# A change to a kernel

A Trainium2 kernel in Tile. Each change is traced through the code before it is run; then its result is given, and at the end why.

## The inputs

From the reference program:

~~~python
D_MODEL = 1024
BATCH = 1
SEQ = 256
DEPTH = 1
EPS = 1e-6
NEG_INF = -1e30
DN_HEADS = 4
DN_DK = 128
DN_DV = 128
DN_KEY_W = DN_HEADS * DN_DK
DN_VAL_W = DN_HEADS * DN_DV
DN_CONV = 4
DN_CHUNK = 64
N_DIR = 2
DA_GROUPS = ((128, 1), (512, 4), (2048, 16))
DA_HEADS = 4
DA_HD = 128
DA_W = len(DA_GROUPS) * DA_HEADS * DA_HD
RP_BUCKETS = 32
RP_MAX_DIST = 1024
PEER_HEADS = 8
PEER_NKEYS = 128
PEER_QDIM = 256
PEER_TOPK = 16
PEER_EXPERTS = PEER_NKEYS * PEER_NKEYS
PEER_TOKEN_BLOCK = 128
IN_WIDTHS = (DN_KEY_W, DN_KEY_W, DN_VAL_W, DN_VAL_W, N_DIR * DN_HEADS, N_DIR * DN_HEADS,
             DA_W, DA_W, DA_W, D_MODEL, D_MODEL)
DEPTH_2 = 2
N_MIXERS = 2
N_NSA_LAYERS = (DEPTH_2 + 1) // 2
N_HGRN_LAYERS = DEPTH_2 // 2
NSA_HEADS = 16
NSA_KV_GROUPS = 4
NSA_GROUP_SIZE = NSA_HEADS // NSA_KV_GROUPS
NSA_HEAD_DIM = D_MODEL // NSA_HEADS
NSA_Q_DIM = NSA_HEADS * NSA_HEAD_DIM
NSA_KV_DIM = NSA_KV_GROUPS * NSA_HEAD_DIM
CMP_BLOCK = 32
CMP_STRIDE = 16
SEL_BLOCK = 64
def setup_inputs(seed=0):
    out = dict(first_inputs(seed))
    for name, value in second_inputs(seed + 1).items():
        if name != "x":
            out[name + "_2"] = value
    return out
def setup_inputs(seed=0):
    import zlib
    import numpy as np
    out = dict(_drawn_inputs(seed))
    spreads = {}
    factors = {'dn_out_norm': 3.255,
     'ada_b_2': 3.428,
     'norm_g_2': 6.272,
     'nsa_q_gain_2': 8.0,
     'nsa_k_gain_2': 8.0,
     'nsa_cmp_pe_2': 8.0,
     'hgrn_lower_bounds_2': 8.0,
     'hgrn_out_gain_2': 8.0}
    for name, (base, spread) in spreads.items():
        noise = np.random.default_rng([zlib.crc32(name.encode()), seed]).standard_normal(out[name].shape)
        drawn = base * np.exp(spread * noise) if base else spread * noise
        out[name] = jnp.asarray(drawn.astype(out[name].dtype))
    for name, factor in factors.items():
        out[name] = (out[name] * factor).astype(out[name].dtype)
    return out
~~~

## The kernel

This version passes the check below. Parts that the changes do not touch are left out, as marked.

~~~python
import math
from contextlib import ExitStack
import numpy as np
import concourse.bass as bass
import concourse.tile as tile
from concourse import mybir
from concourse.bass import ds
F32 = mybir.dt.float32
F32R = mybir.dt.float32r
BF16 = mybir.dt.bfloat16
U32 = mybir.dt.uint32
I32 = mybir.dt.int32
AF = mybir.ActivationFunctionType
ALU = mybir.AluOpType
AX = mybir.AxisListType
PSUM = bass.MemoryType.PSUM
DRAM = bass.MemoryType.DRAM
P = 128
T = 256
D = 1024
KC = 8
EPS = 1e-6
NEG = -1e30
# ... lines 24 to 29 stand in the diff
                    ("ada_b", 96), ("qg", 1), ("kg", 3), ("pe", 32), ("lbnd", 16), ("hog", 1), ("c", 8)):
        pos[name] = (off, off + n)
        off += n
    return pos, off
COLS, NCOLS = _layout()
CONST = {n: i * P + (i > 3) * 2 for i, n in enumerate(
    ("ident", "blk", "tris", "iota", "tri0", "tri1", "neg0", "neg1"))}
NCONST = 4 * P + 2
def body(tc, A, out, stop=None, start=None):
    nc = tc.nc
    pe, dve, act, pool, sp = nc.tensor, nc.vector, nc.scalar, nc.gpsimd, nc.sync
    top = ExitStack()
    cst = top.enter_context(tc.tile_pool(name="cst", bufs=1))
    psa = top.enter_context(tc.tile_pool(name="psa", bufs=4, space=PSUM))
    drm = top.enter_context(tc.tile_pool(name="drm", bufs=1, space=DRAM))
    def pa(shape, name="pa"):
        return psa.tile(shape, F32, name=name, tag="pa")
    PB = {}
    def open_pb(n):
        PB["es"] = ExitStack()
        PB["b"] = PB["es"].enter_context(tc.tile_pool(name="psb", bufs=n, space=PSUM))
        PB["x"] = PB["es"].enter_context(tc.tile_pool(name="psx", bufs=4 - n, space=PSUM)) if n < 4 else None
    def pb(shape, name="pb"):
        return PB["b"].tile(shape, F32, name=name, tag="pb")
    XP = ExitStack()
    def open_x(again=False):
        return XP.enter_context(tc.tile_pool(name="xp" + "2" * again, bufs=1, side="right")).tile([P, 2, D], F32, name="x")
# ... lines 57 to 64 left out
    def load_masks(pool_, n, after):
        cu[0] = pool_.tile([P, n, P], mybir.dt.uint8, name="cu")
        with tc.tile_pool(name="cut", bufs=1) as cp:
# ... lines 68 to 76 left out
    def col(name, i=0, n=None):
        o = COLS[name][0] + i
        return cols[:, o:o + (1 if n is None else n)]
    ident, iota = C("ident"), C("iota")
    half = [cf[:, NCONST - 2 + i:NCONST - 1 + i] for i in range(2)]
    ones_r = cst.tile([P, P], F32R, name="ones_r")
    act.activation(ones_r, ident, AF.Copy, scale=0.0, bias=1.0)
    ones = ones_r.bitcast(F32)
# ... lines 85 to 90 left out
    ST = {"es": ExitStack()}
    def stream_pool(nraw, nsplit):
        ST["p"] = ST["es"].enter_context(tc.tile_pool(name="st", bufs=1))
        ST["raw"], ST["sp"] = nraw, nsplit
    def load(src, after=None, name="w"):
        w = ST["p"].tile([P, 1024], F32, name=name, tag="w", bufs=ST["raw"])
        if after is not None:
            pool.tensor_copy(w[:, 0:1], after)
        sp.dma_start(w, src)
        return w
    def split(w, n=1024, lo=None, of=None):
        if of and type(of[0]) is not type(w):
            wh, wl = [of[0].tile([P, n], F32R, name=of[1] + i, tag=of[1], bufs=2) for i in "hl"]
        elif of:
            wh, wl = of
        else:
            wh, wl = [ST["p"].tile([P, 1024], F32R, name="w" + i, tag="w" + i, bufs=ST["sp"]) for i in "hl"]
        act.copy(wh[:, :n], w[:, :n])
        (lo or dve).tensor_sub(wl[:, :n], w[:, :n], wh[:, :n].bitcast(F32))
        return wh, wl
    def stream(src, lo=None):
        return split(src() if callable(src) else load(src), lo=lo)
    def r3(ap, a):
        return ap.rearrange("p (a b) -> p a b", a=a)
    def mm3(ps, lh, ll, rh, rl, first, last):
        pe.matmul(ps, lh, rh, start=first, stop=False)
        pe.matmul(ps, lh, rl, start=False, stop=False)
        pe.matmul(ps, ll, rh, start=False, stop=last)
    def proj_c(ps, wh, wl, xh, xl, nk=KC):
        for k in range(nk):
            pe.matmul(ps, wh[:, k], xh[:, k], start=k == 0, stop=False)
            pe.matmul(ps, wh[:, k], xl[:, k], start=False, stop=False)
        for k in range(nk):
            pe.matmul(ps, wl[:, k], xh[:, k], start=False, stop=k == nk - 1)
    def proj_pair(ps, srcs, xh, xl, lo=(None, None), first=False):
        if not first:
            for j in range(2):
                wh, wl = stream(srcs[j], lo[j])
                proj_c(ps[:, j], r3(wh, 8), r3(wl, 8), xh, xl)
            return
        ws = [[r3(w, 8) for w in (srcs[j] if type(srcs[j]) is tuple else stream(srcs[j], lo[j]))] for j in range(2)]
        for k in range(KC):
            for j in range(2):
                for i in range(2):
                    pe.matmul(ps[:, j], ws[j][i][:, k], xh[:, k], start=i + j + k == 0, stop=False)
        for k in range(KC):
            for j in range(2):
                pe.matmul(ps[:, j], ws[j][0][:, k], xl[:, k], start=False, stop=j + k == KC)
    def rsqrt(pool_, v, n, tag, outs=None):
# ... lines 140 to 142 left out
        dve.tensor_scalar(s, v.bitcast(U32), 1, None, op0=ALU.logical_shift_right)
# ... lines 144 to 151 left out
    RD = D ** -0.5
    def sums(pool_, n, name):
        ss = pool_.tile([P, 2, n + 1], F32, name=name, bufs=1)
        pool.memset(ss[:, :, n:n + 1], EPS)
        return ss
    def rstd(pool_, ss, tag, out=None):
        v = pool_.tile([P, 2], F32, name="ssv", tag=tag + "v", bufs=1)
        dve.tensor_reduce(v, ss, axis=AX.X, op=ALU.add)
        return rsqrt(pool_, v, 2, tag, out is not None and (out,))
    def chunk_t(pool_, src, n, ss, dst, copy=None):
        for b in range(2 if ss is not None else 0):
            sq = pool_.tile([P, T], F32, name="sq", tag="csq", bufs=1)
            act.activation(sq, src[:, b, n * T:(n + 1) * T], AF.Square, scale=RD, accum_out=ss[:, b, n:n + 1])
        ps = pa([P, 2, T])
        for j in range(2):
            for b in range(2):
                o = (2 * n + j) * P
                pe.transpose(ps[:, j, b * P:(b + 1) * P], src[:, b, o:o + P], ident)
        (copy or dve.tensor_copy)(dst, ps)
    def norm_scale(xt, rs, a_cols, b_cols, xh, xl):
        rb = pa([P, T], "rb")
        for b in range(2):
            pe.matmul(rb[:, b * P:(b + 1) * P], rs[:, b:b + 1].to_broadcast([P, P]), ident, start=True, stop=True)
        for k in range(KC):
            f = xt[k]
            dve.scalar_tensor_tensor(f, f, a_cols[:, k:k + 1], rb, op0=ALU.mult, op1=ALU.mult)
            if b_cols is None:
                act.copy(xh[:, k], f)
                (pool if k % 2 else dve).tensor_sub(xl[:, k], f, xh[:, k].bitcast(F32))
            else:
                c = b_cols[:, k:k + 1]
                act.activation(xh[:, k], f, AF.Identity, bias=c)
                dve.scalar_tensor_tensor(xl[:, k], f, c, xh[:, k].bitcast(F32), op0=ALU.add, op1=ALU.subtract)
    def norm_t(pool_, src, a_cols, b_cols, xh, xl, ready=None, copy=None):
        ss = sums(pool_, 4, "nss") if ready is None else ready
        xt = [pool_.tile([P, 4, T], F32, name="nxt", tag=f"nxt{i}", bufs=1) for i in range(2)]
# ... lines 188 to 194 stand in the diff
        ST["es"].close()
        XP.close()
        PB["es"].close()
        top.close()
    def proj_t(alloc, tiles, xh, xl):
        ps = [alloc([P, T]) for _ in range(2)]
        for i, (wh, _) in enumerate(tiles):
            for b in range(2):
                xs = slice(b * P, (b + 1) * P)
                for k in range(4):
                    w = r3(wh, 4)[:, k]
                    pe.matmul(ps[b], xh[:, 4 * i + k, xs], w, start=i + k == 0, stop=False)
                    pe.matmul(ps[b], xl[:, 4 * i + k, xs], w, start=False, stop=False)
        for i, (_, wl) in enumerate(tiles):
            for b in range(2):
                for k in range(4):
                    pe.matmul(ps[b], xh[:, 4 * i + k, b * P:(b + 1) * P], r3(wl, 4)[:, k], start=False, stop=i + k == 4)
        return ps
    def proj_part(ps, tiles, ks, xh, xl):
        for x_, part in ((xh, 0), (xh, 1), (xl, 0)):
# ... lines 215 to 218 left out
    def proj_small(pool_, src, n, xh, xl, tag):
        w = pool_.tile([P, KC, n], F32, name="wsm", tag=tag + "w", bufs=1)
        sp.dma_start(w, src)
        wh = pool_.tile([P, KC, n], F32R, name="wsh", tag=tag + "wh", bufs=1)
        wl = pool_.tile([P, KC, n], F32R, name="wsl", tag=tag + "wl", bufs=1)
        act.copy(wh, w)
        dve.tensor_sub(wl, w, wh.bitcast(F32))
        ps = pa([n, T])
# ... lines 227 to 229 left out
        ps = pa([P, 2, n])
# ... lines 231 to 248 left out
        dve.tensor_scalar(v, pst, scale, eps, op0=ALU.mult, op1=ALU.add)
# ... lines 250 to 253 left out
        ps = pa([64, T])
# ... lines 255 to 277 left out
    mod = cst.tile([P, 96], F32, name="mod")
    mod_d = drm.tile([4, 3 * D], F32, name="mod_d")
    def ada(pool_, o0, o1, nw, hl_tag, eng, after=None):
        cs = pool_.tile([P, 8], F32, name="cs", tag="cs", bufs=1)
        act.activation(cs, col("c", 0, 8), AF.Tanh, scale=0.5)
        dve.tensor_scalar(cs, cs, 0.5, 0.5, op0=ALU.mult, op1=ALU.add)
        dve.tensor_mul(cs, cs, col("c", 0, 8))
        pend = []
        def column_sums(acc):
            hl = split(acc, 512, pool, (pool_, hl_tag))
            ps = pa([P, 512], "ps_ada")
            for i in range(2):
                pe.matmul(ps, ones_r, hl[i][:, 0:512], start=i == 0, stop=i == 1)
            return ps
        def to_columns(o, ps):
            for j in range(4):
                js = slice(j * P, (j + 1) * P)
                dve.tensor_tensor_reduce(ps[:, js], ps[:, js], ident, 1.0, 0.0, ALU.mult, ALU.add, mod[:, o + j:o + j + 1])
        for o in range(o0, o1, 4):
            acc = pool_.tile([P, 512], F32, name="aacc", tag="aacc", bufs=1)
            for k in range(KC):
                w = pool_.tile([P, 512], F32, name="aw", tag="aw", bufs=nw)
                if after is not None and 2 * (o - o0) + k < nw:
                    pool.tensor_copy(w[:, 0:1], after)
                sp.dma_start(w, A["ada_w"][o * 2 + k])
                if k == 0:
                    eng.tensor_scalar_mul(acc, w, cs[:, 0:1])
                elif eng is pool:
                    pool.tensor_scalar_mul(w, w, cs[:, k:k + 1])
                    pool.tensor_add(acc, acc, w)
                else:
                    dve.scalar_tensor_tensor(acc, w, cs[:, k:k + 1], acc, op0=ALU.mult, op1=ALU.add)
                if k == 4 and pend:
                    to_columns(*pend.pop())
                if k < KC - 1:
                    yield
            pend.append((o, column_sums(acc)))
# ... lines 315 to 325 stand in the diff
        es = ExitStack()
        open_pb(4)
        mx = es.enter_context(tc.tile_pool(name="mx", bufs=1))
        am = es.enter_context(tc.tile_pool(name="am", bufs=1))
        def step(n):
            for _ in range(n):
                next(gen, None)
        cx[0] = mx.tile([P, 4 * P], F32, name="cx")
        def tl(shape, name, tag=None, bufs=1, dt=F32, p_=None):
            return (p_ or mx).tile(shape, dt, name=name, tag=tag or name, bufs=bufs)
        with tc.tile_pool(name="nrm", bufs=1) as np_:
            xh, xl = None, None
            xh = mx.tile([P, KC, T], F32R, name="xh", tag="xh")
            xl = mx.tile([P, KC, T], F32R, name="xl", tag="xl")
            norm_t(np_, x, col("norm_mix", 0, 8), None, xh, xl)
        oah = mx.tile([P, 4, T], F32R, name="oah")
        oal = mx.tile([P, 4, T], F32R, name="oal")
        esd = ExitStack()
        dn = esd.enter_context(tc.tile_pool(name="dn", bufs=1))
        est = ExitStack()
        dq = est.enter_context(tc.tile_pool(name="dq", bufs=1))
        qkv = dq.tile([P, 12, T], F32, name="qkv")
        pst = pb([P, 2, 8], "pstat")
        with tc.tile_pool(name="cv", bufs=1) as cv:
            for c in range(0, 12, 2):
# ... lines 351 to 356 left out
                acc = cv.tile([P, 2, T], F32, name="cacc", tag="cacc", bufs=2)
# ... lines 358 to 393 left out
                if c == 4:
                    ps = pa([P, 80])
                    psg, pss, psl = r3(ps[:, 0:16], 2), r3(ps[:, 16:32], 2), r3(ps[:, 32:64], 4)
# ... lines 397 to 402 left out
                    gc = tl([P, 2, 8], "gc")
# ... lines 404 to 415 left out
                    gen = ada(am, 0, NADA, 3, "ahl", pool, beta[:, 0, 0:1])
# ... lines 417 to 427 left out
        at = esa.enter_context(tc.tile_pool(name="at", bufs=1, side="right"))
# ... lines 429 to 440 left out
        def tmp(name, bufs=2):
# ... lines 442 to 445 left out
        for b in range(2):
            bs = slice(b * P, (b + 1) * P)
            for d in range(2):
# ... lines 449 to 480 left out
                xm, xt = tmp("xm"), tmp("xt")
# ... lines 482 to 522 left out
        sc = esd.enter_context(tc.tile_pool(name="sc", bufs=1))
        od = [sc.tile([P, 4, T], F32, name=f"od{d}") for d in range(2)]
        S = {}
# ... lines 526 to 557 left out
        for hp in range(2):
            qk = at.tile([P, 2, 3, 2, T], F32, name="qk", tag="qk", bufs=1)
            for s in range(2):
                for g_ in range(3):
                    ps = pb([P, 2, T])
                    for j in range(2):
                        wh, wl = stream(A["w_in"][ti])
# ... lines 565 to 610 left out
        at = es.enter_context(tc.tile_pool(name="mg", bufs=1, side="right"))
# ... lines 612 to 614 left out
        for c in range(0, 4, 2):
            ps = pb([P, 2, T])
            for j in range(2):
                wh, wl = stream(A["w_in"][12 + c + j])
# ... lines 619 to 632 left out
        for j in range(KC):
            ps = pb([P, 2, T])
            for i in range(2):
                wh, wl = stream(A["w_in"][ti])
# ... lines 637 to 651 left out
        for _ in gen:
            pass
        esd.close()
        mh = mx.tile([P, KC, T], F32R, name="mh", tag="xh")
        ml = mx.tile([P, KC, T], F32R, name="ml", tag="xl")
        for j in range(KC):
            tg = tgs[j]
            wh, wl = stream(A["w_br"][j])
            wh, wl = r3(wh, 8), r3(wl, 8)
            ps = pa([P, 2, T])
            proj_c(ps[:, 0], wh[:, 0:4], wl[:, 0:4], odh, odl, 4)
            proj_c(ps[:, 1], wh[:, 4:8], wl[:, 4:8], oah, oal, 4)
            dve.scalar_tensor_tensor(tg, tg, 1.0, ps, op0=ALU.add, op1=ALU.mult)
            dve.tensor_add(tg[:, 0], tg[:, 0], tg[:, 1])
            act.mul(mh[:, j], tg[:, 0], 0.5)
            dve.scalar_tensor_tensor(ml[:, j], tg[:, 0], 0.5, mh[:, j].bitcast(F32), op0=ALU.mult, op1=ALU.subtract)
        for n in range(4):
            tiles = [stream(A["w_out"][2 * n + i]) for i in range(2)]
            for b, ps in enumerate(proj_t(pa, tiles, mh, ml)):
                xs = x[:, b, n * T:(n + 1) * T]
                dve.tensor_add(xs, xs, ps)
        es.close()
# ... lines 674 to 680 stand in the diff
        pool.memset(s2[:, 0, :, 2], EPS)
# ... lines 682 to 737 stand in the diff
                                         (2, ALU.logical_shift_right), (3, ALU.bitwise_and))):
                dve.tensor_scalar(ia[:, i], cif, n, None, op0=op)
            dve.tensor_copy(ia[:, 4], cif)
            dve.tensor_copy(fa, ia)
# ... lines 742 to 775 stand in the diff
            for j in range(2):
                for b in range(2):
                    if c % 4 + j == 0:
                        pss[b] = pa([P, 4, P])
                    pe.matmul(pss[b][:, c % 4 + j], qh[:, j, b * P:(b + 1) * P], sk[:, (c + j) % 8], start=True, stop=True)
            if c % 4 == 2:
                for b in range(2):
                    act.copy(sc[b][:, c - 2:c + 2], pss[b])
# ... lines 784 to 927 stand in the diff
        rs = rsqrt(nx, v, 4, "fa")
        for b in range(2):
            (pool.tensor_scalar_mul if b else lambda o, i, s: act.activation(o, i, AF.Copy, scale=s))(
                x[:, b], x[:, b], rs[:, b:b + 1])
        es.close()
        return ut, rs[:, 2:4], esn
    def modulation(pool_, m, tag=""):
        a = pool_.tile([P, 8], F32, name="ma", tag="ma" + tag, bufs=1)
        dve.scalar_tensor_tensor(a, mod[:, 24 * m + 8:24 * m + 16], 1.0, col("norm_g", 8 * m, 8),
                                 op0=ALU.add, op1=ALU.mult)
        return a, mod[:, 24 * m:24 * m + 8]
    def gate_row(gr, m):
        sp.dma_start(gr, mod_d[m:m + 1, 2 * D:3 * D].to_broadcast([P, D]))
    def add_gated(pool_, gr, n, pss, tag):
        for b, ps in enumerate(pss):
            t = pool_.tile([P, T], F32, name="agt", tag=tag, bufs=2)
            dve.tensor_mul(t, ps, gr[:, n * T:(n + 1) * T])
            xs = x[:, b, n * T:(n + 1) * T]
            dve.tensor_add(xs, xs, t)
    def out_raw(src):
        return [load(src[i]) for i in range(4)]
    def out_proj(pool_, src, raws, gr, oh, ol, hook, layer, begun=None):
        tiles = begun[0] if begun else [split(w, lo=pool if i else None) for i, w in enumerate(raws[:2])]
# ... lines 951 to 968 left out
    def router(early, layer):
        pool_ = early
# ... lines 971 to 975 left out
        ps = pa([P, 20])
# ... lines 977 to 980 left out
        ss = sums(pool_, 4, "rss")
        lt = [None]
        def take(pool_, n):
            if n == 0:
                lt[0] = pb([20, T], "lt")
            p_ = early if n == 3 else pool_
            xc = p_.tile([P, 2, T], F32, name="rxc", bufs=1)
            chunk_t(p_, x, n, ss, xc)
            for j in range(2):
                k = 2 * n + j
                pe.matmul(lt[0], wa[:, k], xc[:, j], start=k == 0, stop=k == KC - 1)
        def done():
# ... lines 993 to 1003 left out
    def nsa(pre=None):
        esr, es = ExitStack(), ExitStack()
        rt = esr.enter_context(tc.tile_pool(name="rt", bufs=1))
        np_ = es.enter_context(tc.tile_pool(name="np", bufs=1))
        def tl(shape, name, bufs=1, dt=F32, p_=None):
            return (p_ or np_).tile(shape, dt, name=name, tag=name, bufs=bufs)
        fl = lambda ap: ap.rearrange("p a b -> p (a b)")
        xh, xl = tl([P, KC, T], "xh3", dt=F32R), tl([P, KC, T], "xl3", dt=F32R)
# ... lines 1012 to 1016 left out
        else:
            with tc.tile_pool(name="nrm4", bufs=1) as tp:
# ... lines 1019 to 1021 left out
        np_ = esq.enter_context(tc.tile_pool(name="nq", bufs=1))
# ... lines 1023 to 1025 left out
        ga = tl([P, 2, 48], "ga")
# ... lines 1027 to 1031 left out
        hn = esn.enter_context(tc.tile_pool(name="hn", bufs=1))
# ... lines 1033 to 1044 left out
        def compress():
# ... lines 1046 to 1060 left out
            raw, sq = tl([P, 60], "kraw", p_=hn), tl([P, 60], "ksq", p_=hn)
# ... lines 1062 to 1079 left out
        for c in range(0, 16, 2):
# ... lines 1081 to 1091 left out
            sq = tl([P, 2, T], "hsq", 2, p_=hn)
# ... lines 1093 to 1112 left out
        st, _ = stat_rows(chain)
        spread()
        ps = proj_small(hn, A["nsa_gl"], 48, xh, xl, "gl")
        act.activation(ga, ps, AF.Tanh, scale=0.5)
        dve.tensor_scalar(ga, ga, 0.5, 0.5, op0=ALU.mult, op1=ALU.add)
        take, done = router(rt, 0)
        esn.close()
        ap_ = esq.enter_context(tc.tile_pool(name="nat", bufs=1))
# ... lines 1121 to 1126 left out
        pc = tl([P, 2, 16, 15], "pc", p_=ap_)
# ... lines 1128 to 1131 left out
        for qb in range(2):
            qs = slice(qb * P, (qb + 1) * P)
            nb = 15 if qb else 7
# ... lines 1135 to 1151 left out
        ps = pb([120, 2, T])
# ... lines 1153 to 1157 left out
        def weights_t(j, base):
            h, _ = hd(j, base)
            rows = slice(64 * base, 64 * base + 64)
            pst = [pb([P, 3, P]) for _ in range(2)]
            for qb in range(2):
# ... lines 1163 to 1173 left out
                for s in range(2):
                    act.activation(s_[:, s, :nk], s_[:, s, :nk], AF.Exp, scale=-1.0, bias=m[:, s:s + 1],
                                   accum_out=m[:, 2 + s:3 + s])
# ... lines 1177 to 1188 left out
        def values_of(j, pt):
            po = pa([P, T], "po")
            for step in range(5):
                for base in range(2):
                    h, g_ = hd(j, base)
                    o = po[64 * base:64 * base + 64]
                    vg = lambda kb, s: v[:, kb, s, 64 * g_:64 * g_ + 64]
# ... lines 1196 to 1212 left out
        ap_ = es.enter_context(tc.tile_pool(name="no", bufs=1))
        gr = tl([P, D], "grow", p_=ap_)
# ... lines 1215 to 1219 left out
        load_rest(0, 99, of=4)
# ... lines 1221 to 1224 left out
        load_rest(0, 99, of=5)
    ahead = [[], []]
    def moe_src(layer, n):
        pr, r = divmod(n, 12)
# ... lines 1229 to 1235 left out
    def load_ahead(layer, after=None):
# ... lines 1237 to 1254 left out
    def load_rest(layer, n, after=None, of=3):
        for _ in range(min(n, sum(NMS[:of]) - len(ahead[layer]))):
# ... lines 1257 to 1268 left out
    def moe(layer):
        m_ = 2 * layer + 1
        es = ExitStack()
        mp = es.enter_context(tc.tile_pool(name="mp", bufs=1))
        cur = [mp]
        def tl(shape, name, bufs=1, dt=F32):
            return cur[-1].tile(shape, dt, name=name, tag=name, bufs=bufs)
        fl = lambda ap: ap.rearrange("p a b -> p (a b)")
        a, b_ = modulation(mp, m_)
        gr = mgr[0]
        cur.append(es.enter_context(tc.tile_pool(name="md", bufs=1)))
# ... lines 1280 to 1288 left out
        og, el = tl([P, 2, 4], "og"), tl([P, 2, 4, 4], "el")
# ... lines 1290 to 1302 left out
        ps = pa([P, 2, 16])
        one = ones_r.bitcast(F32)
# ... lines 1305 to 1313 left out
        dve.reduce_max(cnt, ps2, axis=AX.X)
# ... lines 1315 to 1339 left out
        for _ in dispatch(0):
# ... lines 1341 to 1352 left out
        wt = tl([P, 2, 16], "wt")
# ... lines 1354 to 1363 left out
        cur[-1] = esk.enter_context(tc.tile_pool(name="me", bufs=1))
        mload = weights(layer)
        acc = [[pb([P, 512], f"macc{b}{n}") for n in range(2)] for b in range(2)]
# ... lines 1367 to 1442 left out
        for pr in range(8):
# ... lines 1444 to 1523 left out
    def hgrn():
        ep, eq = ExitStack(), ExitStack()
        hx = ep.enter_context(tc.tile_pool(name="hx", bufs=1, side="right"))
# ... lines 1527 to 1531 left out
        two = [split(raws[i], lo=pool, of=(hy, f"hws{i}")) for i in range(2)]
        stream_pool(4, 2)
        esr, es = ExitStack(), ExitStack()
        rt = esr.enter_context(tc.tile_pool(name="rt", bufs=1))
        hp_ = es.enter_context(tc.tile_pool(name="hg", bufs=1))
        def tl(shape, name, bufs=1, dt=F32, p_=None):
            return (p_ or hp_).tile(shape, dt, name=name, tag=name, bufs=bufs)
        fl = lambda ap: ap.rearrange("p a b -> p (a b)")
        xh, xl = tl([P, KC, T], "xh5", dt=F32R), tl([P, KC, T], "xl5", dt=F32R)
# ... lines 1541 to 1543 left out
        proj_pair(ps0, two, xh, xl, first=True)
        eq.close()
        esq = ExitStack()
        hq = esq.enter_context(tc.tile_pool(name="hq", bufs=1))
        load_masks(hq, 7, rsx[:, 0:1])
        q, kx, cum, gt = (tl([P, 8, T], n, p_=hq) for n in ("hq", "hk", "hcum", "hgt"))
# ... lines 1550 to 1587 left out
        at = [tl([P, 8, P], f"hat{b}", p_=hq) for b in range(2)]
# ... lines 1589 to 1595 left out
        for b in range(2):
            bs = slice(b * P, (b + 1) * P)
# ... lines 1598 to 1604 left out
        for i, L in enumerate((1, 2, 4, 8, 16, 32, 64)):
            e = lp.tile([P, 8, T], F32, name="he", tag="he", bufs=2)
            r = lambda t: t.rearrange("p h (n w) -> p (h n) w", w=2 * L)
            nb = 8 * T // (2 * L)
# ... lines 1609 to 1614 left out
            for b in range(2):
                bs = slice(b * P, (b + 1) * P)
# ... lines 1617 to 1621 left out
            if i == 3:
                take, done = router(rt, 1)
# ... lines 1624 to 1639 left out
        ob = esq.enter_context(tc.tile_pool(name="ob", bufs=1))
# ... lines 1641 to 1644 left out
        for c in range(0, 8, 2):
            po = pa([P, 2, T])
            for j in range(2):
                h = c + j
                hs = slice(h * P, (h + 1) * P)
# ... lines 1650 to 1653 left out
            sq = ob.tile([P, 2, T], F32, name="hsq2", tag="hsq2", bufs=2)
# ... lines 1655 to 1664 left out
        tiles = [split(w, lo=pool if i else None) for i, w in enumerate(raws[:2])]
        pp = [pa([P, T]) for _ in range(2)]
# ... lines 1667 to 1676 left out
        oo = es.enter_context(tc.tile_pool(name="oo", bufs=1))
        gr = tl([P, D], "grow", p_=oo)
# ... lines 1679 to 1685 left out
        load_rest(1, 99, of=4)
# ... lines 1687 to 1690 left out
        load_rest(1, 99, of=5)
    if start in (None, "peer", "nsa"):
        stream_pool(4, 2)
    if start is not None:
        with tc.tile_pool(name="lbp", bufs=1) as lbp:
# ... lines 1696 to 1700 left out
    if start == "peer":
        open_pb(4)
        with tc.tile_pool(name="adp", bufs=1) as adp:
# ... lines 1704 to 1712 left out
    if start not in (None, "peer"):
        open_pb(4)
        with tc.tile_pool(name="adp", bufs=1) as adp:
# ... lines 1716 to 1722 left out
    def route(layer):
        with tc.tile_pool(name="rou", bufs=1) as rp:
            take, done = router(rp, layer)
# ... lines 1726 to 1740 left out
        load_rest(0, 99, of=5)
# ... lines 1742 to 1755 left out
        load_rest(1, 99, of=5)
# ... lines 1757 to 1768 left out
    same = a // 64 == b // 64
# ... lines 1770 to 1803 left out
def _pack(I):
# ... lines 1805 to 1815 left out
    parts = {"norm_mix": ck(I["norm_mix"][0]), "norm_ffn": ck(I["norm_ffn"][0]), "conv": conv,
             "onorm": ck(I["dn_out_norm"][0]), "norm_g": ck(I["norm_g_2"].reshape(-1)), "ada_b": ck(I["ada_b_2"].reshape(-1)),
             "qg": dup(I["nsa_q_gain_2"]), "kg": dup(I["nsa_k_gain_2"][0]),
             "pe": pe_, "lbnd": ck(I["hgrn_lower_bounds_2"].reshape(-1)), "hog": ck(I["hgrn_out_gain_2"][0]), "c": ck(I["c_2"][0])}
    v["cols"] = np.concatenate([parts[n] for n in COLS], 1)
    w = I["w_in"][0]
    v["w_ab"] = w[:, 2048:2064].reshape(8, P, 16).transpose(1, 0, 2)
    v["alog"] = np.concatenate([I["dn_a_log"][0].reshape(1, 8), I["dn_dt_bias"][0].reshape(1, 8)], 1)
    c0 = _ctiles(w[:, :2048])
    aq, ak = _ctiles(w[:, 2064:3600]), _ctiles(w[:, 3600:5136])
    av = _ttiles(w[:, 5136:6672])
    gd, ga = _ctiles(w[:, 6672:7696]), _ctiles(w[:, 7696:8720])
    seq = [c0]
    for hp in range(2):
        for t in (aq, ak):
            for g in range(3):
                seq.append(t[4 * g + 2 * hp:4 * g + 2 * hp + 2])
        for g in range(3):
            u = 2 * g + hp
            seq.append(av[2 * u:2 * u + 2])
    for j in range(8):
        seq += [gd[j:j + 1], ga[j:j + 1]]
    v["w_in"] = np.concatenate(seq, 0)
    v["w_br"] = np.concatenate([_ctiles(I["w_branch_dn"][0]), _ctiles(I["w_branch_da"][0])], 2)
# ... lines 1840 to 1847 stand in the diff
    q = w[:, :1024].reshape(D, 2, 2, 4, 64).transpose(0, 1, 3, 2, 4).reshape(D, D)
    kc, vc, ks, vs, kw, vw = (w[:, c:c + 256] for c in cut[:6])
    cv = np.concatenate([kc.reshape(D, 4, 1, 64), vc.reshape(D, 4, 1, 64)], 2).reshape(D, 512)
    v["nsa_c"] = _ctiles(np.concatenate([cv, ks, kw, q], 1))
    v["nsa_v"] = _ttiles(np.concatenate([vs, vw], 1))
    v["nsa_gl"] = w[:, cut[6]:].reshape(8, P, 48).transpose(1, 0, 2)
    w1 = I["nsa_cmp_w1_2"][0].reshape(2, 32, 64, 64)
    v["cmp_w1"] = w1.transpose(0, 2, 1, 3).reshape(P, 32 * 64)
    w2 = I["nsa_cmp_w2_2"][0]
    b2 = np.zeros((P, 2, P), np.float32)
    b2[:64, 0, :64], b2[64:, 0, 64:], b2[:64, 1, 64:], b2[64:, 1, :64] = w2[0], w2[1], w2[0], w2[1]
    v["cmp_w2"] = b2.reshape(P, 2 * P)
    wo = I["nsa_w_out_2"][0].reshape(2, 2, 4, 64, D).transpose(0, 2, 1, 3, 4).reshape(D, D)
    v["nsa_out"] = _ttiles(wo)
    w = I["hgrn_w_in_2"][0]
    v["hg_c"] = _ctiles(np.concatenate([w[:, D:2 * D], w[:, :D], w[:, 3 * D:]], 1))
    v["hg_v"] = _ttiles(w[:, 2 * D:3 * D])
    v["hg_out"] = _ttiles(I["hgrn_w_out_2"][0])
    r = np.concatenate([I["moe_router_group_2"], I["moe_router_expert_2"]], 2)
    v["moe_r"] = r.reshape(2, 8, P, 20).transpose(0, 2, 1, 3)
# ... lines 1868 to 1875 left out
def build(I, stop=None, start=None):
# ... lines 1877 to 1892 left out
~~~

## The check

Each version is built for the chip and then run in the instruction-level simulator with its race detector on. The run must end, and the outputs must be finite and agree with the reference within bounds. A version can fail by a data race, a semaphore race, a deadlock, NaN or inf, wrong values, a read of memory that it has not written, or a refusal by the build. The simulator fills memory that was never written with NaN and refuses most reads of bytes that still belong to an earlier tile. Tile gives a tile its slot at its first write; tiles of one tag take their slots in the order in which the code first writes them, while other ready work may be reordered; a deadlock over slots is found when the kernel is built.

## Change 1, to the kernel above

~~~diff
--- before.py
+++ after.py
@@ -24,6 +24,7 @@
 CAP = 64
 NADA = 24
 NS = (3, 0, 0, 0, 0)
+NG = (8, 9)
 def _layout():
     pos, off = {}, 0
     for name, n in (("norm_mix", 8), ("norm_ffn", 8), ("conv", 48), ("onorm", 1), ("norm_g", 32),
@@ -188,7 +189,9 @@
         for n in range(4):
             chunk_t(pool_, src, n, ss if ready is None else None, xt[n // 2][:, n % 2 * 2:n % 2 * 2 + 2],
                     copy)
-        norm_scale([xt[k // 4][:, k % 4] for k in range(KC)], rstd(pool_, ss, "nr"), a_cols, b_cols, xh, xl)
+        rs = rstd(pool_, ss, "nr")
+        norm_scale([xt[k // 4][:, k % 4] for k in range(KC)], rs, a_cols, b_cols, xh, xl)
+        return rs
     def finish():
         for cs in (slice(0, 512), slice(512, 768), slice(768, D)):
             sp.dma_start(out[:, cs].rearrange("(b p) d -> p b d", b=2), x[:, :, cs])
@@ -315,11 +318,34 @@
             yield
         if pend:
             to_columns(*pend.pop())
+    def ada_pe(pool_, o0, o1):
+        cs = pool_.tile([P, 8], F32, name="cs", tag="cs", bufs=1)
+        act.activation(cs, col("c", 0, 8), AF.Tanh, scale=0.5)
+        dve.tensor_scalar(cs, cs, 0.5, 0.5, op0=ALU.mult, op1=ALU.add)
+        dve.tensor_mul(cs, cs, col("c", 0, 8))
+        for o in range(o0, o1, 16):
+            n = min(4, (o1 - o) // 4)
+            ps = pa([P, 512], "ps_ada")
+            for k in range(KC):
+                for j in range(n):
+                    w = pool_.tile([P, 512], F32, name="aw", tag="aw", bufs=6)
+                    sp.dma_start(w, A["ada_w"][(o + 4 * j) * 2 + k])
+                    pe.matmul(ps[32 * j:32 * j + 1], cs[:, k:k + 1], w, start=k == 0, stop=k == KC - 1)
+                    yield
+            r = pool_.tile([P, 512], F32, name="arow", tag="arow", bufs=1)
+            pc = pa([P, 16], "pc_ada")
+            for j in range(n):
+                act.copy(r[32 * j:32 * j + 1], ps[32 * j:32 * j + 1])
+                for c in range(4):
+                    pe.matmul(pc[:, 4 * j + c:4 * j + c + 1], r[32 * j:32 * j + 1, c * P:(c + 1) * P],
+                              ones[32 * j:32 * j + 1, 0:1], start=True, stop=True)
+            dve.tensor_copy(mod[:, o:o + 4 * n], pc[:, 0:4 * n])
+            yield
     def ada_done(pool_):
         dve.tensor_add(mod, mod, col("ada_b", 0, 96))
         ps = pa([96, P], "ps_mod")
         pe.transpose(ps, mod, ident)
-        mt = pool_.tile([96, P], F32, name="modt", tag="aw", bufs=2)
+        mt = pool_.tile([96, P], F32, name="modt", tag="modt", bufs=1)
         act.copy(mt, ps)
         sp.dma_start(mod_d.rearrange("m (j p) -> (m j) p", p=P), mt)
     def mixers():
@@ -674,7 +700,6 @@
         PB["es"].close()
         open_pb(4)
     def peer():
-        nonlocal x
         es = ExitStack()
         pp = es.enter_context(tc.tile_pool(name="pp", bufs=1))
         s2 = cst.tile([P, 2, 2, 3], F32, name="s2")
@@ -682,56 +707,42 @@
         pool.memset(s2[:, 1, :, 2], 0.0)
         xh = pp.tile([P, KC, T], F32R, name="xh2", tag="xh2", bufs=1)
         xl = pp.tile([P, KC, T], F32R, name="xl2", tag="xl2", bufs=1)
-        i1t = pp.tile([P, T], BF16, name="i1t")
-        i2t = pp.tile([P, T], BF16, name="i2t")
-        gt = [pp.tile([P, T], BF16, name=f"gt{i}") for i in range(3)]
+        xn = pp.tile([P, 2, D], F32, name="xn")
+        gf = pp.tile([P, D], F32, name="gf")
+        sp.dma_start(gf, A["norm_ffn_row"].to_broadcast([P, D]))
         with tc.tile_pool(name="nrm2", bufs=1) as np_:
-            norm_t(np_, x, col("norm_ffn", 0, 8), None, xh, xl)
-        x_d = drm.tile([P, 2 * D], F32, name="x_d")
-        sp.dma_start(x_d, x.rearrange("p b d -> p (b d)"))
-        XP.close()
-        wt = pp.tile([P, 2, P, P], F32, name="wt")
-        ndone = [0, 0]
-        def scratch(b):
-            base, o = wt[:, b, 48:P].rearrange("p e t -> p (e t)"), [0]
-            def take(shape, dt=F32):
-                n = 1
-                for v in shape:
-                    n *= v
-                ap = base[:, o[0]:o[0] + n]
-                o[0] += n
-                if dt is not F32:
-                    ap = ap.bitcast(dt)
-                return ap.rearrange("p (a b) -> p a b", a=shape[0]) if len(shape) == 2 else ap
-            return take
-        take = [scratch(b) for b in range(2)]
-        sc = [take[b]([16, P]) for b in range(2)]
-        qhs = [take[b]([2, T]) for b in range(2)]
+            rs = norm_t(np_, x, col("norm_ffn", 0, 8), None, xh, xl)
+            for b in range(2):
+                dve.scalar_tensor_tensor(xn[:, b], x[:, b], rs[:, b:b + 1], gf, op0=ALU.mult, op1=ALU.mult)
+        sp.dma_start(gf, A["norm_final"].to_broadcast([P, D]))
+        sc = [pp.tile([P, 16, P], F32, name=f"sc{b}") for b in range(2)]
+        ix = [pp.tile([P, P], U32, name=f"ix{b}") for b in range(2)]
+        gt = [pp.tile([P, P], F32, name=f"gt{b}") for b in range(2)]
+        tk = es.enter_context(tc.tile_pool(name="tk", bufs=2))
+        gp = es.enter_context(tc.tile_pool(name="gp", bufs=1))
         def top16(v, i, s):
             dve.max(v[:, 0:8], s)
             dve.max_index(i[:, 0:8], v[:, 0:8], s)
             dve.match_replace(s, v[:, 0:8], s, -3.0e38)
             dve.max(v[:, 8:16], s)
             dve.max_index(i[:, 8:16], v[:, 8:16], s)
-        def topk(b):
-            sv, si, sf = take[b]([16, 16]), take[b]([16, 16], U32), take[b]([16, 16])
-            cv, ci = take[b]([8, 16]), take[b]([8, 16], U32)
-            cands = [take[b]([112]) for _ in range(2)]
-            ia, fa, sel = take[b]([5, P], U32), take[b]([5, P]), take[b]([3, P])
-            eqs = [take[b]([64, 16]) for _ in range(2)]
-            gs, gr = take[b]([2, 8]), take[b]([P])
-            for c in range(16):
-                top16(sv[:, c], si[:, c], sc[b][:, c])
+        def topk(b, u):
+            sv, si, sf = tk.tile([P, 4, 16], F32, name="sv"), tk.tile([P, 4, 16], U32, name="si"), tk.tile([P, 4, 16], F32, name="sf")
+            cv, ci = tk.tile([P, 2, 16], F32, name="cv"), tk.tile([P, 2, 16], U32, name="ci")
+            ia, fa = tk.tile([P, 5, 32], U32, name="ia"), tk.tile([P, 5, 32], F32, name="fa")
+            sel = tk.tile([P, 3, 32], F32, name="sel")
+            for c in range(4):
+                top16(sv[:, c], si[:, c], sc[b][:, 4 * u + c])
                 yield
             dve.tensor_copy(sf, si)
-            for h in range(8):
-                cand = cands[h % 2]
+            for j in range(2):
+                cand = tk.tile([P, 112], F32, name="cand")
                 for o, (a0, a1, nb) in ((0, (0, 4, 16)), (64, (4, 16, 4))):
                     n = a1 - a0
                     dve.tensor_add(cand[:, o:o + n * nb].rearrange("p (a b) -> p a b", a=n),
-                                   sv[:, 2 * h, a0:a1, None].to_broadcast([P, n, nb]),
-                                   sv[:, 2 * h + 1, None, 0:nb].to_broadcast([P, n, nb]))
-                top16(cv[:, h], ci[:, h], cand)
+                                   sv[:, 2 * j, a0:a1, None].to_broadcast([P, n, nb]),
+                                   sv[:, 2 * j + 1, None, 0:nb].to_broadcast([P, n, nb]))
+                top16(cv[:, j], ci[:, j], cand)
                 yield
             cif = ci.rearrange("p a b -> p (a b)")
             for i, (n, op) in enumerate(((4, ALU.logical_shift_right), (15, ALU.bitwise_and),
@@ -742,34 +753,28 @@
             dve.tensor_scalar(fa[:, 4], fa[:, 4], 64.0, None, op0=ALU.is_ge)
             dve.scalar_tensor_tensor(fa[:, 2], fa[:, 2], -12.0, fa[:, 0], op0=ALU.add, op1=ALU.subtract)
             dve.tensor_sub(fa[:, 3], fa[:, 3], fa[:, 1])
-            dve.tensor_mul(fa[:, 2:4], fa[:, 2:4], fa[:, 4:5].to_broadcast([P, 2, P]))
+            dve.tensor_mul(fa[:, 2:4], fa[:, 2:4], fa[:, 4:5].to_broadcast([P, 2, 32]))
             dve.tensor_add(fa[:, 0:2], fa[:, 0:2], fa[:, 2:4])
             yield
             for i in range(2):
-                for h in range(0, 8, 4):
-                    eq = eqs[h // 4]
-                    dve.tensor_tensor(eq, fa[:, i, 16 * h:16 * h + 64, None].to_broadcast([P, 64, 16]),
-                                      iota[:, None, 0:16].to_broadcast([P, 64, 16]), op=ALU.is_equal)
-                    for j in range(4):
-                        dve.tensor_mul(eq[:, 16 * j:16 * j + 16], eq[:, 16 * j:16 * j + 16],
-                                       sf[:, 2 * (h + j) + i, None, :].to_broadcast([P, 16, 16]))
-                    dve.tensor_reduce(sel[:, i, 16 * h:16 * h + 64], eq, axis=AX.X, op=ALU.add)
-                    yield
-            ge = sel[:, 2].rearrange("p (a b) -> p a b", a=8)
-            dve.tensor_tensor(ge, cv, cv[:, :, 0:1].to_broadcast([P, 8, 16]), op=ALU.subtract)
+                eq = tk.tile([P, 32, 16], F32, name="eq")
+                dve.tensor_tensor(eq, fa[:, i, :, None].to_broadcast([P, 32, 16]),
+                                  iota[:, None, 0:16].to_broadcast([P, 32, 16]), op=ALU.is_equal)
+                for j in range(2):
+                    dve.tensor_mul(eq[:, 16 * j:16 * j + 16], eq[:, 16 * j:16 * j + 16],
+                                   sf[:, 2 * j + i, None, :].to_broadcast([P, 16, 16]))
+                dve.tensor_reduce(sel[:, i], eq, axis=AX.X, op=ALU.add)
+                yield
+            us = slice(32 * u, 32 * u + 32)
+            dve.scalar_tensor_tensor(sel[:, 2], sel[:, 0], float(P), sel[:, 1], op0=ALU.mult, op1=ALU.add)
+            dve.tensor_copy(ix[b][:, us], sel[:, 2])
+            ge = gt[b][:, us].rearrange("p (a b) -> p a b", a=2)
+            gs = tk.tile([P, 2, 2], F32, name="gs")
+            dve.tensor_tensor(ge, cv, cv[:, :, 0:1].to_broadcast([P, 2, 16]), op=ALU.subtract)
             act.activation(ge, ge, AF.Exp)
             dve.tensor_reduce(gs[:, 0], ge, axis=AX.X, op=ALU.add)
             dve.reciprocal(gs[:, 1], gs[:, 0])
-            dve.tensor_mul(ge, ge, gs[:, 1, :, None].to_broadcast([P, 8, 16]))
-            ps = pb([P, 3, P])
-            for i in range(3):
-                pe.transpose(ps[:, i], sel[:, i], ident)
-            bs = slice(b * P, (b + 1) * P)
-            for i, o in enumerate((i1t, i2t, gt[0])):
-                act.copy(o[:, bs], ps[:, i])
-            dve.tensor_sub(gr, ps[:, 2], gt[0][:, bs])
-            dve.tensor_copy(gt[1][:, bs], gr)
-            dve.tensor_sub(gt[2][:, bs], gr, gt[1][:, bs])
+            dve.tensor_mul(ge, ge, gs[:, 1, :, None].to_broadcast([P, 2, 16]))
             yield
         pss, late = [None, None], []
         def scores(c, qh, sk):
@@ -784,144 +789,75 @@
         for c in range(0, 16, 2):
             sk = r3(load(A["sk"][c // 8]), 8) if c % 8 == 0 else sk
             ps = pa([P, 2, T])
-            proj_pair(ps, A["wq"][c:c + 2], xh, xl, (None, pool), c == 0)
+            proj_pair(ps, A["wq"][c:c + 2], xh, xl, (pool, pool) if c == 0 else (None, None), c == 0)
             if late:
                 scores(*late.pop())
-            qh = qhs[c // 2 % 2]
+            qh = pp.tile([P, 2, T], F32, name="qh", tag="qh", bufs=2)
             act.copy(qh, ps)
             late.append((c, qh, sk))
         scores(*late.pop())
-        esg = ExitStack()
-        gp = esg.enter_context(tc.tile_pool(name="gp", bufs=1))
-        def up(pr, lo=(None, None)):
-            ps = pa([P, 2, T], "psu")
-            for j in range(2):
-                wh, wl = stream(A["pu"][2 * pr + j], lo[j])
-                proj_c(ps[:, j], r3(wh, 8), r3(wl, 8), xh, xl)
-            psv = ps.rearrange("p e (b t) -> p b e t", b=2)
-            w = wt[:, :, 2 * pr:2 * pr + 2]
-            ndone[0] = 2 * pr + 2
-            full, part = divmod(ndone[1], P)
-            if ndone[1]:
-                ag = gp.tile([P, 2, 2, P], F32, name="ag", tag="ag", bufs=3)
-            if full:
-                act.activation(ag[:, 0:full], psv[:, 0:full], AF.Gelu_apprx_tanh)
-            if part:
-                act.activation(ag[:, full, :, 0:part], psv[:, full, :, 0:part], AF.Gelu_apprx_tanh)
-                act.activation(w[:, full, :, part:], psv[:, full, :, part:], AF.Gelu_apprx_tanh)
-            if full + (part > 0) < 2:
-                act.activation(w[:, full + (part > 0):], psv[:, full + (part > 0):], AF.Gelu_apprx_tanh)
-            if full:
-                fl = lambda ap: ap[:, 0:full].rearrange("p b e t -> p b (e t)")
-                dve.tensor_mul(fl(w), fl(w), fl(ag))
-            if part:
-                dve.tensor_mul(w[:, full, :, 0:part], w[:, full, :, 0:part], ag[:, full, :, 0:part])
-        NB, GE = 4, (dve, dve, dve)
-        iot = gp.tile([P, P, NB], BF16, name="iot", tag="aacc", bufs=1)
-        pool.tensor_copy(iot, iota[:, :, None].to_broadcast([P, P, NB]))
-        def gates(b):
-            def hots(t0):
-                tb = lambda ap: ap[:, b * P + t0:b * P + t0 + NB][:, None, :].to_broadcast([P, P, NB])
-                o12 = gp.tile([P, 2, P, NB], BF16, name="o12", tag="ga", bufs=2)
-                og = gp.tile([P, 2, P, NB], BF16, name="og", tag="gb", bufs=2)
-                og2 = gp.tile([P, P, NB], BF16, name="og2", tag="gc", bufs=2)
-                o2, o1 = o12[:, 0], o12[:, 1]
-                dve.tensor_tensor(o1, iot, tb(i1t), op=ALU.is_equal)
-                parts = (og[:, 0], og[:, 1], og2)
-                for p, g, eng in zip(parts, gt, GE):
-                    eng.tensor_mul(p, o1, tb(g))
-                dve.tensor_tensor(o2, iot, tb(i2t), op=ALU.is_equal)
-                return o2, parts
-            nxt = hots(0)
-            for t0 in range(0, P, NB):
-                o2, parts = nxt
-                ps = pb([P, NB, P], "psg")
-                for i in range(NB):
-                    for j, p in enumerate(parts):
-                        pe.matmul(ps[:, i], o2[:, :, i], p[:, :, i], start=j == 0, stop=j == 2)
-                if t0 + NB < P:
-                    nxt = hots(t0 + NB)
-                psv = ps.rearrange("p t i -> p i t")
-                w = wt[:, b, :, t0:t0 + NB]
-                n = ndone[0]
-                dve.tensor_mul(w[:, 0:n], w[:, 0:n], psv[:, 0:n])
-                act.copy(w[:, n:P], psv[:, n:P])
-                ndone[1] = b * P + t0 + NB
-                yield
-        def weave(gen, total, prs, lo):
-            done = 0
-            for i, pr in enumerate(prs):
-                up(pr, lo)
-                m = total * (i + 1) // len(prs)
-                while done < m:
-                    next(gen, None)
-                    done += 1
-            for _ in gen:
-                pass
-        n1, n2, n3, nu = 9, 17, 24, 42
-        weave(topk(0), 30, range(0, n1), (pool, pool))
-        weave(gates(0), 32, range(n1, n2), (pool, pool))
-        weave(topk(1), 30, range(n2, n3), (pool, pool))
-        weave(gates(1), 32, range(n3, nu), (None, pool))
         acc = [[pb([P, 512], f"acc{b}{n}") for n in range(2)] for b in range(2)]
-        def down(pr):
-            w = wt[:, :, 2 * pr:2 * pr + 2]
-            if pr < 63:
-                wgh = gp.tile([P, 2, 2, P], F32R, name="wgh", tag="ga", bufs=2)
-                wgl = gp.tile([P, 2, 2, P], F32R, name="wgl", tag="gb", bufs=2)
-            else:
-                own = [pp.tile([P, 2048], F32R, name="w" + i, tag=f"x{i}2", bufs=1) for i in "hl"]
-                wgh, wgl = (t[:, 1024:1536].rearrange("p (b e t) -> p b e t", b=2, e=2) for t in own)
-            fl = lambda ap: ap.rearrange("p b e t -> p b (e t)")
-            act.copy(fl(wgh), fl(w))
-            dve.tensor_sub(fl(wgl), fl(w), fl(wgh.bitcast(F32)))
-            vs = []
-            for j in range(2):
-                e = 2 * pr + j
-                of = [w[:, 0:1024] for w in own] if e == P - 1 else None
-                vs.append(split(load(A["pv"][e * P:(e + 1) * P]), lo=pool if j and pr < 63 else None, of=of))
-                passes = ((wgh, vs[j][0]), (wgl, vs[j][0]), (wgh, vs[j][1]))
-                sums_ = [(b, n) for n in range(2) for b in range(2)]
-                for p, (b, n) in ([(p, s) for s in sums_ for p in passes] if e == P - 1 else
-                                  [(p, s) for p in passes for s in sums_]):
-                    pe.matmul(acc[b][n], p[0][:, b, j], p[1][:, 512 * n:512 * n + 512], start=e == 0 and p is passes[0],
-                              stop=e == P - 1 and p is passes[2])
-        gen = ada(gp, NADA, 96, 2, "gc", dve)
-        xr = wt[:, 0, 0:16].rearrange("p e t -> p (e t)")
-        gf = wt[:, 0, 16:24].rearrange("p e t -> p (e t)")
-        for pr in range(64):
-            if pr + 1 >= nu and pr < 63:
-                up(pr + 1)
-            down(pr)
-            for _ in range(2 if pr < nu - 1 else 3 if pr < 62 else NADA):
-                next(gen, None)
-            if pr == 62:
-                ada_done(gp)
-            if pr == 48:
-                sp.dma_start(xr, x_d)
-                sp.dma_start(gf, A["norm_final"].to_broadcast([P, D]))
-        esg.close()
-        x = open_x(True)
+        ac = {}
+        def up(b, u, s):
+            if s == 0:
+                ac[b, u] = gp.tile([P, 32], F32, name="ac", tag="ac", bufs=3)
+            h = ac[b, u]
+            k = 32 * u + s
+            w = gp.tile([P, D], F32, name="ug", tag="ug", bufs=NG[0])
+            pool.indirect_dma_start(w, None, A["pu"], bass.IndirectOffsetOnAxis(ap=ix[b][:, k:k + 1], axis=0))
+            dve.tensor_tensor_reduce(w, w, xn[:, b], 1.0, 0.0, ALU.mult, ALU.add, h[:, s:s + 1])
+            if s % 16 == 15:
+                hs = h[:, s - 15:s + 1]
+                act.activation(hs, hs, AF.Gelu_apprx_tanh)
+                dve.tensor_mul(hs, hs, gt[b][:, k - 15:k + 1])
+        def down(b, u, s):
+            k = 32 * u + s
+            w = gp.tile([P, D], F32, name="vg", tag="vg", bufs=NG[1])
+            pool.indirect_dma_start(w, None, A["pv"], bass.IndirectOffsetOnAxis(ap=ix[b][:, k:k + 1], axis=0))
+            dg = gp.tile([P, P], F32, name="dg", tag="dg", bufs=4)
+            act.mul(dg, ident, ac[b, u][:, s:s + 1])
+            for n in range(2):
+                pe.matmul(acc[b][n], dg, w[:, 512 * n:512 * n + 512], start=k == 0, stop=k == P - 1)
         esn = ExitStack()
         nx = esn.enter_context(tc.tile_pool(name="nx", bufs=1, side="right"))
         ut = nx.tile([P, KC, T], F32, name="ut")
-        sq, sq2 = nx.tile([P, 512], F32, name="sq1"), nx.tile([P, 512], F32, name="sq2")
-        for n in range(2):
-            for b in range(2):
-                t, g = xr[:, b * D + 512 * n:b * D + 512 * n + 512], gf[:, 512 * n:512 * n + 512]
+        def final(b):
+            for n in range(2):
+                t = gp.tile([P, 512], F32, name="ft", tag="ft", bufs=2)
+                sq = gp.tile([P, 512], F32, name="fs", tag="fs", bufs=2)
                 u = x[:, b, 512 * n:512 * n + 512]
-                dve.tensor_add(t, t, acc[b][n])
+                dve.tensor_add(t, u, acc[b][n])
                 act.activation(sq, t, AF.Square, scale=RD, accum_out=s2[:, 0, b, n:n + 1])
-                (pool if b else dve).tensor_mul(u, t, g)
-                if (b, n) != (1, 1):
-                    dve.tensor_tensor_reduce(sq2, u, u, 1.0 / D, 0.0, ALU.mult, ALU.add, s2[:, 1, b, n:n + 1])
-            for k in range(4 * n, 4 * n + 4, 2):
-                ps = pa([P, 2, T])
-                for j in range(2):
-                    for b in range(2):
-                        pe.transpose(ps[:, j, b * P:(b + 1) * P], x[:, b, (k + j) * P:(k + j + 1) * P], ident)
-                (dve.tensor_copy if k == 2 else act.copy)(ut[:, k:k + 2], ps)
-        act.activation(sq, u, AF.Square, scale=RD, accum_out=s2[:, 1, 1, 1:2])
+                dve.tensor_mul(u, t, gf[:, 512 * n:512 * n + 512])
+                act.activation(sq, u, AF.Square, scale=RD, accum_out=s2[:, 1, b, n:n + 1])
+                ps = pa([P, 4, P])
+                for j in range(4):
+                    pe.transpose(ps[:, j], x[:, b, (4 * n + j) * P:(4 * n + j + 1) * P], ident)
+                act.copy(ut[:, 4 * n:4 * n + 4, b * P:(b + 1) * P], ps)
+        units = [(b, u) for b in range(2) for u in range(4)]
+        gen = ada_pe(gp, NADA, 96)
+        for _ in topk(*units[0]):
+            pass
+        pend = topk(*units[1])
+        for i in range(9):
+            for s in range(32):
+                if i < 8:
+                    up(*units[i], s)
+                if i:
+                    down(*units[i - 1], s)
+                if s % 2:
+                    next(pend, None)
+                if i < 8:
+                    next(gen, None)
+            if i + 2 < 8:
+                pend = topk(*units[i + 2])
+            if i == 4:
+                final(0)
+            if i == 7:
+                for _ in gen:
+                    pass
+                ada_done(gp)
+        final(1)
         v = nx.tile([P, 4], F32, name="s2v")
         dve.tensor_reduce(v.rearrange("p (a b) -> p a b", a=2), s2, axis=AX.X, op=ALU.add)
         dve.scalar_tensor_tensor(v[:, 2:4], v[:, 0:2], EPS, v[:, 2:4], op0=ALU.mult, op1=ALU.add)
@@ -1840,8 +1776,9 @@
     v["w_out"] = _ttiles(I["w_out"][0])
     v["wq"] = _ctiles(I["peer_wq"][0])
     v["sk"] = I["peer_sub_keys"][0].reshape(2, 8, P, P).transpose(0, 3, 1, 2).reshape(2, P, 1024)
-    v["pu"] = I["peer_u"][0].reshape(P, P, 8, P).transpose(0, 3, 2, 1).reshape(P, P, 1024)
+    v["pu"] = I["peer_u"][0]
     v["pv"] = I["peer_v"][0]
+    v["norm_ffn_row"] = I["norm_ffn"][0].reshape(1, D)
     v["norm_final"] = I["norm_final"].reshape(1, D)
     w = I["nsa_w_in_2"][0]
     cut = [1024 + 256 * n for n in range(7)]
~~~

### Trace

1. Hunks in order.
- `NG = (8, 9)`: slot counts for tags `ug` and `vg`.
- `norm_t` returns `rs`, the tile from `rstd`.
- New `ada_pe`: tags `cs`, `aw` (bufs 6), `arow`; PSUM tiles `ps_ada` and `pc_ada` under tag `pa` (4 slots); matmul operands at partitions 0, 32, 64, 96; writes `mod[:, 24:96]`.
- `ada_done`: `mt` moves to its own tag `modt`.
- `peer`: `x` stays in place; new `xn`, `gf`, `sc`, `ix`, `gt` and pool `tk`; `gp` moves to `es`; `x_d`, `wt`, `XP.close()` go.
- `topk(b, u)` handles 2 heads and writes `ix[b][:, us]`, `gt[b][:, us]`.
- `qh` becomes a tile with 2 slots.
- `up`/`down` gather rows by indirect DMA; `acc[b][n]` takes the four `pb` banks; `final(b)`; a new schedule; `esg` and `open_x(True)` go.
- `_pack`: `pu` unpermuted, new `norm_ffn_row`.

2. Order of pool release. `esn` opens `nx` on the right side and is returned open. Before the change `xp` was closed, `xp2` opened, then `nx` above it. Now `xp` stays and `nx` lies above it; `finish` closes `XP` last on the right side. The pool `at` ("mg", right) closes with `es` in `mixers`. On the left `pp`, `tk`, `gp` all close with `es` in reverse order. The nesting holds.

3. SBUF per partition, in KiB. `pp`: xh 8, xl 8, xn 8, gf 4, sc 16, ix 1, gt 1, qh 4 = 50. `gp`: ug 32, vg 36, dg 2, aw 12, arow 2, ft 4, fs 4, modt 0.5, small about 0.4 = 93. `tk`: about 5 times 2 = 10. `nx`: ut 8. `x` 8. Stream pool: 16 + 8 + 8 = 32. The sum is about 201 plus `cst` (cf about 2, cols about 1, ones_r 0.5, mod 0.4, others left out), about 205 to 206. In bytes: pp 51200; gp 32768+36864+2048+12288+2048+4096+4096+512+384+32 = 95136; tk per slot 768+256+1280+384+448+2048+32 = 5216, twice 10432; ut 8192 plus about 200; x 8192; stream 32768; visible cst 2056+1012+512+384+48 = 4012. Total about 210130 bytes. The Trainium skill, "SBUF — State Buffer", gives about 208 KiB usable. About 2700 bytes remain for padding and the `cst` tiles on left-out lines. The space is tight but not shown to overflow.

4. `rs` is read inside the `nrm2` block, so its pool is still live. `gf` is loaded with `norm_ffn_row`, read by both `xn` products, then reloaded with `norm_final`; one tile, so Tile orders the second DMA behind the reads. `build` is left out, so how `norm_ffn_row` becomes a key of `A` is not traced.

5. Yield counts. `topk` yields 4 + 2 + 1 + 2 + 1 = 10 times; each round gives 16 calls of `next(pend)`, so the generator ends within the round. Unit 0 runs before the loop, unit 1 in round 0, unit i+2 (created after round i) in round i+1, and it is used by `up` in round i+2. At i = 5 unit 7 is created, run in round 6, used in round 7. Every `ix` column is written before the gather reads it.

6. `ac` has 3 slots; `ac[unit i]` is written in round i and read in round i+1, so two are live. GELU and the gate are applied at s = 15 and 31, before round i+1. `down` for b = 0 runs in rounds 1 to 4 with `start` at k = 0 and `stop` at k = 127; `final(0)` follows round 4, `final(1)` round 8. Each `acc` is a full bank, one group each. The product `dg.T @ w` scales row p by `ac[p, s]`, which is the weighted sum per token. The index `sel0*128 + sel1` is at most 16383, exact in fp32, and within the 16384 rows. Repeated indices sit on the source side of a gather.

7. `ada_pe` counts. o = 24, 40, 56, 72 give n = 4; o = 88 gives n = 2. Yields: 4·33 + 17 = 149, below 256, so it ends in round 4. The largest weight index is (88+4)·2+7 = 191, the same as `o*2+k` at o = 92 in `ada`. Slots of `pa`: `ps_ada`, `pc_ada` and the `ps` of `final(0)` never exceed 4 live.

8. Does one bank hold four interleaved groups safely? `ps[32*j:32*j+1]` lies in quadrant j. The Trainium skill, "PSUM — Partial Sum Buffer", states that the first matmul of a group clears bits only on the quadrants it writes, and groups in different quadrants are independent. With M = 1 each start touches quadrant j alone. All four matmuls have K = 128 from partition 0, so they are column tiles, which may share a bank. The output start 96 is among the allowed positions 0/32/64/96. The copies `act.copy(r[32*j...], ps[32*j...])` read only written partitions.

9. The `pc` matmuls. For j = 0..3 the operands `r[32*j:32*j+1, ...]` and `ones[32*j:32*j+1, 0:1]` start at partition 32j with K = 1, so each j is a different row tile. All write `pc[:, 4*j+c]`, 128 partitions of one bank. Is the write of (j=1, c=0) ordered after the write of (j=0, c=3)? Matmul (1, 0) waits for the ScalarE copy into `r[32:33]`. That copy reads `ps` and writes a partition of `r` that the j = 0 matmuls do not read; nothing printed makes it wait for them. Two TensorE instructions get queue order only under Tile, and the columns differ. The same PSUM page states that different row tiles must not write one bank at the same time, that software has to synchronise them, and that such a pair raises the collision error or gives wrong sums at narrow widths. Matmuls starting and ending in program order still overlap in time across row tiles. A wait would arise only if the write to `r[32:33]` were tracked against the reads of the whole tile `r`; the printed lines give disjoint partitions. The suspicion stands: an unsynchronised bank conflict at the first o = 24 block, in round 1.

10. Remaining places. `final(b)` reads `u` from `x` into `t` before overwriting `u`; `s2[:, 0/1, b, n]` is written for all b, n, and column 2 by the memsets. `ut` is filled in all eight chunks for both halves. `ada_done` after round 7 reads all 96 columns of `mod`, 0 to 23 from `mixers`. The in-place `tensor_tensor_reduce(w, w, ...)` overlaps exactly, both inputs from partition 0. `act.mul` takes a per-partition scale, which ScalarE allows. The `nonlocal x` removal is harmless, as `x` is no longer assigned.

11. Weighing. The dataflow, indices and slots close. A refusal at build is possible and would come first: space within about 3 KiB, matmul operands at partition 96, or a builder check on row tiles; none is shown by the printed lines. The fault that the printed lines do show is the `pc_ada` bank written by four row tiles with no semaphore between them. The forecast is a PSUM bank conflict reported as a data race.

Verdict before the run: it fails with a data race (chance of passing: 33 in 100).

### Result

The version failed with a data race.

~~~text
PsumBankConflict: PSUM bank conflict (core 0): PE WRITE(pc_ada_5681) and the earlier PE WRITE(pc_ada_5681) both use PSUM bank 1, partitions 0-31, and nothing orders them: the earlier instruction is PE instruction #3201 and engine PE is only synchronized with PE instructions through #3195. PSUM collision: two Tensor Engine matmuls from different row tiles (stationary operands at SBUF partitions 0 and 32, tiling mode 32x128) write the same PSUM bank quadrant (partitions 0-127 and 0-127) without ordering. The PE array runs different row tiles of one tiling mode concurrently; on trn2 this is NRT error 1004 (PSUM_COLLISION) at 4 or more fp32 columns per matmul and silently wrong sums at 1-2 columns.
Prior Instruction I-5686 :  PE Matmult out=[dt.float32@pc_ada_5681_set+3:[[16, 128], [1, 1]]] in=[dt.float32@ones_r_73_set:[[128, 1], [1, 1]], dt.float32@arow_5680_set+384:[[512, 1], [1, 128]]] start_tensor_calc=True stop_tensor_calc=True tile_size=(32, 128) tile_position=(0, 0) 
Current Instruction I-5688 :  PE Matmult wait:S[Activation_49]>=363 out=[dt.float32@pc_ada_5681_set+4:[[16, 128], [1, 1]]] in=[dt.float32@ones_r_73_set+4096:[[128, 1], [1, 1]], dt.float32@arow_5680_set+16384:[[512, 1], [1, 128]]] start_tensor_calc=True stop_tensor_calc=True tile_size=(32, 128) tile_position=(32, 0) 
~~~

## Trying a fix

Step 9 found this fault. `pc_ada_5681` is the `pc` of `ada_pe`; offsets 3 and 4 are (j=0, c=3) and (j=1, c=0), from row tiles 0 and 32. The wait `Activation_49>=363` covers the row's copy, not PE instruction #3201.

~~~diff
--- before.py
+++ after.py
@@ -334,10 +334,11 @@
                     yield
             r = pool_.tile([P, 512], F32, name="arow", tag="arow", bufs=1)
+            dve.memset(r, 0.0)
             pc = pa([P, 16], "pc_ada")
             for j in range(n):
                 act.copy(r[32 * j:32 * j + 1], ps[32 * j:32 * j + 1])
                 for c in range(4):
-                    pe.matmul(pc[:, 4 * j + c:4 * j + c + 1], r[32 * j:32 * j + 1, c * P:(c + 1) * P],
-                              ones[32 * j:32 * j + 1, 0:1], start=True, stop=True)
+                    pe.matmul(pc[:, 4 * j + c:4 * j + c + 1], r[:, c * P:(c + 1) * P],
+                              ident[:, 32 * j:32 * j + 1], start=True, stop=True)
             dve.tensor_copy(mod[:, o:o + 4 * n], pc[:, 0:4 * n])
             yield
~~~

Every `pc` matmul now contracts all 128 partitions from partition 0, so no two row tiles remain. Column 32j of `ident` selects row 32j of `r`; the memset makes the unused rows finite zeros. No tile is added, so the space total stays. Copies for later j now wait for earlier whole-tile reads, in program order. The main risk is a later fault in the gathers or in `final`, hidden until now. Chance of passing: 73 in 100.

The patched version passed the check.

The run confirms that the patched version builds, runs without the conflict and agrees with the reference; it was not run on a chip. The patch cures the fault: every `pc` matmul now starts at partition 0 and reads all 128 partitions, so a single row tile writes the bank. It gives up overlap between the row groups: each copy into `r` waits for the previous j's matmuls, and the memset is repeated in every block.

## Why change 1 failed

The Trainium skill, "PSUM — Partial Sum Buffer", states the rule: different row tiles must not access one PSUM bank at the same time, and software has to synchronise them. With one column per matmul a chip would risk silently wrong values in `mod`, not status 1004. Before the change `ada` was safe: `pe.matmul(ps, ones_r, hl[i][:, 0:512], ...)` reads all 128 partitions from partition 0, and VectorE's `tensor_tensor_reduce` makes the columns.

The trace in hindsight. Step 9 decided it: the pair, the lone wait on ScalarE and the row-tile rule all hold. Step 3 has one wrong item. The widths in `_layout` sum to 254 columns, so `cols` takes 1016 bytes and the visible `cst` tiles 4016, not 4012. The total stays about 210130 bytes, which changes nothing in its conclusion, though that rested on left-out `cst` tiles. Step 4 rested on the left-out `build`. The runs settle the doubts of steps 4 and 11: the build accepted the space, the new key and, in the failing version, the operands at partition 96. The patched version keeps the four column-tile groups of step 8 in `ps_ada`, and they passed the check.

To carry over. When new matmuls take their operands from different SBUF start partitions (0, 32, 64, 96) with a short contraction, check whether their outputs share a PSUM bank and quadrant. Queue order on TensorE does not separate row tiles of one tiling mode that write the same PSUM bank quadrant, and a wait on another engine's copy does not either, unless it follows from that wait that the earlier matmul is complete.
